# Final combine of the routed and shared expert rows: token-major row layout, part of the sum on the tensor engine, and half-row output stores

A Trainium2 kernel in raw Bass, reviewed for correctness before it was run.

## The reference

~~~python
import jax, jax.numpy as jnp
from jax import lax
import numpy as np
D_MODEL = 1024
BATCH = 1
SEQ = 512
DEPTH = 1
CHUNK = 64
D_MIX = D_MODEL
D_GMLP = D_MIX // 2
GMLP_GROUPS = 4
GMLP_GROUP_DIM = D_GMLP // GMLP_GROUPS
GMLP_BLOCK = 128
D_SB = D_MIX - D_GMLP
SB_HEADS = 8
SB_HEAD_DIM = D_SB // SB_HEADS
SB_QBLOCK = 128
N_EXPERTS = 64
TOP_K = 8
N_GROUPS = 8
TOPK_GROUPS = 4
D_EXPERT = D_MODEL // 4
D_SHARED = D_EXPERT
ROUTED_SCALE = 2.5
EPS = 1e-6
D_IN = 2 * D_GMLP + 3 * D_SB
kernel_name = 'hybrid_gmlp_stickbreak_moe_block'
def rmsnorm(x, g):
    xf = x.astype(jnp.float32)
    y = xf * lax.rsqrt(jnp.mean(xf * xf, axis=-1, keepdims=True) + EPS)
    return (y * g.astype(jnp.float32)).astype(x.dtype)
def layernorm(x, g, b):
    xf = x.astype(jnp.float32)
    mu = jnp.mean(xf, axis=-1, keepdims=True)
    var = jnp.mean(jnp.square(xf - mu), axis=-1, keepdims=True)
    y = (xf - mu) * lax.rsqrt(var + EPS)
    return (y * g.astype(jnp.float32) + b.astype(jnp.float32)).astype(x.dtype)
def gmlp_spatial_gating(u, v, ln_g, ln_b, w_s, b_s):
    B, S, _ = v.shape
    v = layernorm(v, ln_g, ln_b)
    i = jnp.arange(GMLP_BLOCK)
    mask = (i[None, :] // CHUNK) <= (i[:, None] // CHUNK)
    w = jnp.where(mask, w_s, 0.0)
    vb = v.reshape(B, S // GMLP_BLOCK, GMLP_BLOCK, GMLP_GROUPS, GMLP_GROUP_DIM)
    mixed = jnp.einsum('gij,bnjgc->bnigc', w, vb) + b_s.T[None, None, :, :, None]
    return u * mixed.reshape(B, S, D_GMLP)
def stick_breaking_attention(q, k, v):
    S = q.shape[2]
    scale = SB_HEAD_DIM ** -0.5
    outs = []
    for blk in range(S // SB_QBLOCK):
        q0 = blk * SB_QBLOCK
        kv_len = q0 + SB_QBLOCK
        qb = q[:, :, q0:kv_len].astype(jnp.float32)
        kb = k[:, :, :kv_len].astype(jnp.float32)
        vb = v[:, :, :kv_len]
        z = jnp.einsum('bhqd,bhkd->bhqk', qb, kb) * scale
        t = q0 + jnp.arange(SB_QBLOCK)[:, None]
        s = jnp.arange(kv_len)[None, :]
        mask = s < t
        log_1mb = jnp.where(mask, jax.nn.log_sigmoid(-z), 0.0)
        between = lax.cumsum(log_1mb, axis=3, reverse=True) - log_1mb
        a = jnp.where(mask, jnp.exp(jax.nn.log_sigmoid(z) + between), 0.0)
        outs.append(jnp.einsum('bhqk,bhkd->bhqd', a.astype(vb.dtype), vb))
    return jnp.concatenate(outs, axis=2)
def route(h, w_router, router_bias):
    T = h.shape[0]
    scores = jax.nn.sigmoid(h.astype(jnp.float32) @ w_router.astype(jnp.float32))
    biased = scores + router_bias.astype(jnp.float32)
    grouped = biased.reshape(T, N_GROUPS, N_EXPERTS // N_GROUPS)
    group_score = lax.top_k(grouped, 2)[0].sum(-1)
    _, top_groups = lax.top_k(group_score, TOPK_GROUPS)
    group_mask = (top_groups[:, :, None] == jnp.arange(N_GROUPS)[None, None, :]).any(axis=1)
    expert_mask = jnp.repeat(group_mask, N_EXPERTS // N_GROUPS, axis=1)
    masked = jnp.where(expert_mask, biased, -jnp.inf)
    _, idx = lax.top_k(masked, TOP_K)
    w = jnp.take_along_axis(scores, idx, axis=1)
    w = w / jnp.sum(w, axis=-1, keepdims=True) * ROUTED_SCALE
    return jnp.einsum('tk,tke->te', w, jax.nn.one_hot(idx, N_EXPERTS, dtype=jnp.float32))
def moe_ffn(h, w_router, router_bias, w_gate, w_up, w_down, ws_gate, ws_up, ws_down):
    B, S, D = h.shape
    gates = route(h.reshape(B * S, D), w_router, router_bias).reshape(B, S, N_EXPERTS).astype(h.dtype)
    def per_seq(args):
        hs, gs = args
        g = jnp.einsum('sd,edf->sef', hs, w_gate)
        u = jnp.einsum('sd,edf->sef', hs, w_up)
        act = jax.nn.silu(g) * u * gs[:, :, None]
        return jnp.einsum('sef,efd->sd', act, w_down)
    routed = lax.map(per_seq, (h, gates))
    shared = (jax.nn.silu(h @ ws_gate) * (h @ ws_up)) @ ws_down
    return routed + shared
def setup_inputs(seed: int = 0) -> dict:
    key = jax.random.key(seed)
    ks = jax.random.split(key, 24)
    n = lambda k, shape, s: jax.random.normal(k, shape, jnp.float32) * s
    L, D, E, F = DEPTH, D_MODEL, N_EXPERTS, D_EXPERT
    return {
        'x': n(ks[0], (BATCH, SEQ, D), 1.0),
        'c': n(ks[1], (BATCH, D), 1.0),
        'w_ada': n(ks[2], (L, D, 6 * D), 0.5 * D ** -0.5),
        'b_ada': n(ks[3], (L, 6 * D), 0.02),
        'g_pre_mix': 1.0 + n(ks[4], (L, D), 0.02),
        'w_in': n(ks[5], (L, D, D_IN), D ** -0.5),
        'ln_sgu_g': 1.0 + n(ks[6], (L, D_GMLP), 0.02),
        'ln_sgu_b': n(ks[7], (L, D_GMLP), 0.02),
        'w_spatial': n(ks[8], (L, GMLP_GROUPS, GMLP_BLOCK, GMLP_BLOCK), GMLP_BLOCK ** -0.5),
        'b_spatial': 1.0 + n(ks[9], (L, GMLP_GROUPS, GMLP_BLOCK), 0.1),
        'g_branch': 1.0 + n(ks[10], (L, D_MIX), 0.02),
        'w_out': n(ks[11], (L, D_MIX, D), D_MIX ** -0.5),
        'g_post_mix': 1.0 + n(ks[12], (L, D), 0.02),
        'g_pre_ffn': 1.0 + n(ks[13], (L, D), 0.02),
        'w_router': n(ks[14], (L, D, E), D ** -0.5),
        'router_bias': n(ks[15], (L, E), 0.01),
        'w_gate': n(ks[16], (L, E, D, F), D ** -0.5),
        'w_up': n(ks[17], (L, E, D, F), D ** -0.5),
        'w_down': n(ks[18], (L, E, F, D), F ** -0.5),
        'ws_gate': n(ks[19], (L, D, D_SHARED), D ** -0.5),
        'ws_up': n(ks[20], (L, D, D_SHARED), D ** -0.5),
        'ws_down': n(ks[21], (L, D_SHARED, D), D_SHARED ** -0.5),
        'g_post_ffn': 1.0 + n(ks[22], (L, D), 0.02),
    }
def reference(x, c, w_ada, b_ada, g_pre_mix, w_in, ln_sgu_g, ln_sgu_b, w_spatial, b_spatial,
              g_branch, w_out, g_post_mix, g_pre_ffn, w_router, router_bias, w_gate, w_up,
              w_down, ws_gate, ws_up, ws_down, g_post_ffn):
    B, S, D = x.shape
    sc = jax.nn.silu(c)
    for l in range(DEPTH):
        mod = (sc @ w_ada[l] + b_ada[l])[:, None, :]
        sh1, sc1, ga1, sh2, sc2, ga2 = jnp.split(mod, 6, axis=-1)
        h = rmsnorm(x, g_pre_mix[l]) * (1.0 + sc1) + sh1
        proj = h @ w_in[l]
        uv = jax.nn.gelu(proj[..., :2 * D_GMLP])
        u, v = uv[..., :D_GMLP], uv[..., D_GMLP:]
        q, k, vv = jnp.split(proj[..., 2 * D_GMLP:], 3, axis=-1)
        to_heads = lambda t: t.reshape(B, S, SB_HEADS, SB_HEAD_DIM).transpose(0, 2, 1, 3)
        o_sb = stick_breaking_attention(to_heads(q), to_heads(k), to_heads(vv))
        o_sb = o_sb.transpose(0, 2, 1, 3).reshape(B, S, D_SB)
        o_g = gmlp_spatial_gating(u, v, ln_sgu_g[l], ln_sgu_b[l], w_spatial[l], b_spatial[l])
        mixed = jnp.concatenate([rmsnorm(o_g, g_branch[l, :D_GMLP]),
                                 rmsnorm(o_sb, g_branch[l, D_GMLP:])], axis=-1)
        x = x + ga1 * rmsnorm(mixed @ w_out[l], g_post_mix[l])
        h = rmsnorm(x, g_pre_ffn[l]) * (1.0 + sc2) + sh2
        y = moe_ffn(h, w_router[l], router_bias[l], w_gate[l], w_up[l], w_down[l],
                    ws_gate[l], ws_up[l], ws_down[l])
        x = x + ga2 * rmsnorm(y, g_post_ffn[l])
    return x
_drawn_inputs = setup_inputs
def setup_inputs(seed=0):
    import zlib
    import numpy as np
    out = dict(_drawn_inputs(seed))
    spreads = {}
    factors = {'g_pre_mix': 3.143,
     'ln_sgu_g': 6.824,
     'ln_sgu_b': 7.047,
     'g_branch': 4.027,
     'g_post_mix': 3.784,
     'g_post_ffn': 8.0}
    for name, (base, spread) in spreads.items():
        noise = np.random.default_rng([zlib.crc32(name.encode()), seed]).standard_normal(out[name].shape)
        drawn = base * np.exp(spread * noise) if base else spread * noise
        out[name] = __import__('jax').numpy.asarray(drawn.astype(out[name].dtype))
    for name, factor in factors.items():
        out[name] = (out[name] * factor).astype(out[name].dtype)
    return out
~~~

## The kernel before

This version passed the check below.

Parts that the change does not touch are left out, as marked.

~~~python
from contextlib import ExitStack
import concourse.bass as bass
from concourse import mybir
F32 = mybir.dt.float32
F32R = mybir.dt.float32r
BF16 = mybir.dt.bfloat16
I32 = mybir.dt.int32
ALU = mybir.AluOpType
ACT = mybir.ActivationFunctionType
AX_X = mybir.AxisListType.X
P = 128
D = 1024
T = 512
TT = T // P
KD = D // P
KH = KD // 2
WO_RING = 3
DG = 512
GROUPS = 4
HEADS = 8
HD = 64
CHUNK = 64
E = 64
TOPK = 8
EG = 8
EPG = E // EG
TOPG = 4
F = 256
KF = F // P
SCALE_ROUTED = 2.5
EPS = 1e-6
NEG = -1.0e30
BANK = 512
OVER = TOPK * T // P
COLS = E + OVER + 6
VC = 6
NO_ROW = TOPK * T
SLOTS = 2
HC = 1024
DVE_C = 768
def block_kernel(nc, x, c, w_ada, b_ada, g_pre_mix, w_in, ln_sgu_g, ln_sgu_b, w_spatial, b_spatial,
                 g_branch, w_out, g_post_mix, g_pre_ffn, w_router, router_bias, w_gate, w_up,
                 w_down, ws_gate, ws_up, ws_down, g_post_ffn, out):
    with ExitStack() as ctx:
        def sem(name):
            return ctx.enter_context(nc.semaphore(name))
# ... lines 47 to 49 left out
        KB = 1024
# ... lines 51 to 176 left out
        ps = ctx.enter_context(nc.psum_tensor("ps", [P, 8 * BANK], F32))
        def bank(b, n=1):
            return ps[:, b * BANK:(b + n) * BANK]
        h_rows = nc.dram_tensor("h_rows", [T, D], F32, kind="Internal").ap()
        y_rows = nc.dram_tensor("y_rows", [TOPK * T, D], F32, kind="Internal").ap()
# ... lines 182 to 277 left out
        ht_tr = sem("ht_tr")
        hthi_ok = sem("hthi_ok")
        htlo_ok = sem("htlo_ok")
        gu_mm = sem("gu_mm")
        silu_ok = sem("silu_ok")
        act_ok = sem("act_ok")
        at_tr = sem("at_tr")
        actt_ok = sem("actt_ok")
        dn_mm = sem("dn_mm")
        y_ok = sem("y_ok")
        idxs_ok = sem("idxs_ok")
        scattered = [sem(f"scattered{s}") for s in range(SLOTS)]
        slotv_ok = sem("slotv_ok")
        destr_ok = sem("destr_ok")
        y_in = [sem(f"y_in{t}_{g}") for t in range(TT) for g in range(2)]
        ypool_ok = sem("ypool_ok")
        ysum_ok = sem("ysum_ok")
        out_ok = sem("out_ok")
        out_done = sem("out_done")
        ada_v = w_ada.rearrange("(p k) n -> p k n", k=KD)
        win_v = w_in.rearrange("(p k) n -> p k n", k=KD)
        wo_v = w_out.rearrange("(k p) n -> p k n", p=P)
        wg_v = w_gate.rearrange("e (p k) f -> e p (k f)", k=KD)
        wu_v = w_up.rearrange("e (p k) f -> e p (k f)", k=KD)
        wd_v = w_down.rearrange("e (p k) n -> e p (k n)", k=KF)
        y_v = y_rows.rearrange("(r t p) n -> t p r n", r=TOPK, p=P)
        SC1, SH1, GA1, SC2, SH2, GA2 = 1, 0, 2, 4, 3, 5
        def ada_slot(n):
            slots = [m % 3 if m < 9 else m % 2 for m in range(n + 1)]
            same = [m for m in range(n + 1) if slots[m] == slots[n]]
            return slots[n], len(same), same[-2] if len(same) > 1 else None
        CHUNKS = [SC1, SH1, GA1, SC2, SH2, GA2]
        COLG = [DG, 0, 2 * DG, 2 * DG + 512, 2 * DG + 1024]
        PIECES = 2 * len(COLG)
        H1_BANK = [0, 1, 2, 3, 4, 5, 6, 4]
        H2_BANK = [6, 2, 0, 4]
        SH_BANK = [3, 1, 1, 3]
        GU_BANK = [6, 2]
        OV = 2 * BANK
        ZOFF = {3: 0, 2: 512, 0: 896, 1: 1024}
        ZW = {t: P * (t + 1) for t in range(TT)}
        AOFF = {j: ZOFF[TT - 1 - j] for j in range(TT)}
        AW = {j: T - P * j for j in range(TT)}
        ST_X, ST_VS, ST_V, ST_G, ST_S, ST_O = range(6)
        def after(i, s, d):
            n = s + d
            return i + n // 2, n % 2
        def num(i, s):
            return i * 2 + s
        def pair_out(ac, A, ct):
            ac.wait_ge(o_mm, 2 * ct + 2)
            if ct >= 1:
                ac.wait_ge(ss_mm, ct)
            A(sq[:, :], bank(6), ACT.Square)
            A(mixhi[1][:, ct, :], bank(6), ACT.Copy, scale=gb[:, 4 + ct:5 + ct]).then_inc(o_ev, 1)
        block = ctx.enter_context(nc.Block())
        @block.sync
        def _(sp):
            sp.dma_start(c_col[:, :], c.rearrange("(p k) -> p k", k=KD)).then_inc(c_in, 16)
            for n in range(4 * len(CHUNKS)):
                g, q = CHUNKS[n // 4], n % 4
                if n == 2:
                    for t in range(TT):
                        sp.dma_start(xs[:, t, :], x[t * P:(t + 1) * P, :]).then_inc(x_in[t], 16)
                slot, _, before = ada_slot(n)
                if before is not None:
                    sp.wait_ge(ada_used, before + 1)
                if n == 16:
# ... lines 346 to 394 left out
                with sp.Fori(E // 2, m + E // 2) as i:
                    for s in range(SLOTS):
                        e = sp.value_load(eid[0:1, bass.ds(num(i, s), 1)], min_val=0, max_val=E - 1)
                        e_down = sp.value_load(eid[0:1, bass.ds(num(i - 1, s), 1)], min_val=0, max_val=E - 1)
                        refill(i, s, e, e_down)
            for s in range(SLOTS):
                e_down = sp.value_load(eid[0:1, bass.ds(m * 2 + (E - 2 + s), 1)], min_val=0, max_val=E - 1)
                sp.wait_ge(dn_mm, m * 2 + (E - 3 + s))
                load_down(e_down, s)
            for s in range(SLOTS):
                sp.wait_ge(scattered[s], m * 16 + 16 * (E // 2))
            for t in range(TT):
                for g in range(2):
                    sp.dma_start(yall[:, t, 4 * g:4 * g + 4], y_v[t][:, 4 * g:4 * g + 4]).then_inc(y_in[2 * t + g], 16)
            for t in range(TT):
                sp.wait_ge(out_ok, t + 1)
                sp.dma_start(out[t * P:(t + 1) * P, :], xs[:, t, :]).then_inc(out_done, 16)
            sp.wait_ge(out_done, 16 * TT)
        @block.gpsimd
        def _(gp):
            step = [0]
            def then(ins):
                step[0] += 1
                ins.then_inc(pool_step, 1)
                gp.wait_ge(pool_step, step[0])
            last_row, last_routed = gp.to_reg(T - 1), gp.to_reg(NO_ROW - 1)
            def pick(tile, op, fill, pattern, mult, base_=0):
                return gp.affine_select(out=tile, in_=tile, compare_op=op, fill=fill, base=base_,
                                        pattern=pattern, channel_multiplier=mult)
            gp.memset(ones[:, :], 1.0)
            gp.memset(onesb[:, :], 1.0)
            gp.memset(ident[:, :], 0.0)
            gp.memset(identb[:, :], 0.0)
            gp.memset(negmask[:, :], 0.0)
            gp.memset(ustrb[:, :], 1.0)
            gp.iota(iotab[:, :], [[1, P]], base=0, channel_multiplier=0, allow_small_or_imprecise_dtypes=True)
            gp.iota(iot32[:, :], [[1, OVER]], base=0, channel_multiplier=0, allow_small_or_imprecise_dtypes=True)
            gp.iota(eid[:, 0:E], [[1, E]], base=0, channel_multiplier=0)
            then(gp.iota(iote[:, :], [[0, 1]], base=0, channel_multiplier=1, allow_small_or_imprecise_dtypes=True))
            pick(ident[:, :], ALU.not_equal, 1.0, [[-1, P]], 1)
            pick(identb[:, :], ALU.not_equal, 1.0, [[-1, P]], 1)
            pick(negmask[:, :], ALU.is_gt, NEG, [[-1, P]], 1)
# ... lines 437 to 460 left out
            for j in range(2 * KD):
                gp.wait_ge(wohi_ok, j + 1)
                cols = slice((j % 2) * 512, (j % 2 + 1) * 512)
                gp.tensor_tensor(wolo[:, j // 2, cols], woraw[:, j % WO_RING], wohi[:, j // 2, cols].bitcast(F32),
                                 ALU.subtract).then_inc(wolo_ok, 1)
            gp.wait_ge(o_mm, HEADS)
            gp.wait_ge(a_ok, HEADS)
            gp.dma_start(wsgu[:, 0], ws_gate.rearrange("(p k) f -> p k f", k=KD)).then_inc(wsgu_in, 16)
            gp.dma_start(wsgu[:, 1], ws_up.rearrange("(p k) f -> p k f", k=KD)).then_inc(wsgu_in, 16)
            gp.dma_start(wr[:, :, :], w_router.rearrange("(p k) e -> p k e", k=KD)).then_inc(wr_in, 16)
            gp.wait_ge(wo_mm, TT)
            gp.dma_start(wsd[:, :, :], ws_down.rearrange("(p k) n -> p k n", k=KF)).then_inc(wsd_in, 16)
            gp.memset(posb[:, :, E:COLS], -1.0)
            then(gp.memset(vtab[:, :, :, :], 0.0))
            for t in range(TT):
                then(gp.iota(vtab[:, t, :, 0], [[0, COLS]], base=(TT - 1 - t) * P, channel_multiplier=0,
                             allow_small_or_imprecise_dtypes=True))
                then(gp.iota(vtab[:, t, :, 1], [[0, COLS]], base=P, channel_multiplier=-1,
                             allow_small_or_imprecise_dtypes=True))
            gp.sem_inc(const_ok, 1)
            def gather(i, s):
                gp.wait_ge(idx_ok, num(i, s) + 1)
                if not (isinstance(i, int) and i == 0):
                    gp.wait_ge(ht_tr, num(i, s) - 1)
                gp.sem_inc(gather_go, 1)
                gp.indirect_dma_start(out=hg[s][:, :, :].rearrange("p k q -> p (k q)"), out_offset=None,
                                      in_=h_rows, in_offset=bass.IndirectOffsetOnAxis(ap=idxg[s][:, 0:1], axis=0),
                                      bounds_check=last_row, oob_is_err=False).then_inc(gathered[s], 16)
            def scatter(i, s):
                gp.wait_ge(y_ok, num(i, s) + 1)
                gp.wait_ge(idxs_ok, num(i, s) + 1)
                gp.sem_inc(scatter_go, 1)
                gp.indirect_dma_start(out=y_rows, out_offset=bass.IndirectOffsetOnAxis(ap=idxs[s][:, 0:1], axis=0),
                                      in_=ysb[s][:, :], in_offset=None,
                                      bounds_check=last_routed, oob_is_err=False).then_inc(scattered[s], 16)
            def low_rest(i, s, half):
# ... lines 497 to 509 left out
            for half in range(2):
                gp.wait_ge(hi_ok, half + 1)
                cols = slice(half * HC, (half + 1) * HC)
                gp.tensor_tensor(wlo[0][:, :, cols], raw[:, 0, :, cols], whi[:, 0, :, cols].bitcast(F32),
                                 ALU.subtract).then_inc(lo_pool, 1)
            gp.wait_ge(h2_out[0], 16 * TT // 2)
# ... lines 516 to 523 left out
            with gp.If(n > 0):
                with gp.Fori(0, n) as j:
                    e = gp.value_load(eid[0:1, bass.ds(j + E, 1)], min_val=0, max_val=E - 1)
                    gp.tensor_tensor(posb[:, :, bass.ds(j + E, 1)].rearrange("p t b -> p (t b)"),
                                     posb[:, :, bass.ds(e, 1)].rearrange("p t b -> p (t b)"),
                                     offs[:, bass.ds(j, 1)].to_broadcast([P, TT]), ALU.add).then_inc(fill_step, 1)
                    gp.tensor_copy(vtab[:, :, bass.ds(j + E, 1), :].rearrange("p t b v -> p t (b v)"),
                                   vtab[:, :, bass.ds(e, 1), :].rearrange("p t b v -> p t (b v)")).then_inc(fill_step, 1)
            gp.sem_inc(fill_step, 1)
            gp.wait_ge(fill_step, n * 2 + 1)
            gp.sem_inc(fill_ok, 1)
            step_pool(1, 1)
            m = gp.value_load(npair[0:1, 0:1], min_val=0, max_val=OVER // 2)
            with gp.Fori(2, E // 2) as i:
                for s in range(SLOTS):
                    step_pool(i, s)
            with gp.If(m > 0):
                with gp.Fori(E // 2, m + E // 2) as i:
                    for s in range(SLOTS):
                        step_pool(i, s)
            scatter(m + (E // 2 - 2), 1)
            scatter(m + (E // 2 - 1), 0)
            scatter(m + (E // 2 - 1), 1)
            for t in range(TT):
                gp.wait_ge(y_in[2 * t + 1], 16)
                then(gp.tensor_tensor(yall[:, t, 4], yall[:, t, 4], yall[:, t, 5], ALU.add))
                gp.tensor_tensor(yall[:, t, 4], yall[:, t, 4], yall[:, t, 6], ALU.add).then_inc(ypool_ok, 1)
        @block.scalar
        def _(ac):
            A = nc.scalar.activation
            step = [0]
            def then(ins):
                step[0] += 1
                ins.then_inc(a_step, 1)
                ac.wait_ge(a_step, step[0])
            def load(dst, src):
                ac.dma_start(dst, src).then_inc(vec_in, 16)
            def load_row(dst, src):
                ac.dma_start(dst, src).then_inc(row_in, 16)
            load(bsc[:, :], b_ada[SC1 * D:(SC1 + 1) * D].rearrange("(p k) -> p k", k=KD))
            load(bsh[:, :], b_ada[SH1 * D:(SH1 + 1) * D].rearrange("(p k) -> p k", k=KD))
            load(gpm[:, :], g_pre_mix.rearrange("(p k) -> p k", k=KD))
# ... lines 566 to 572 left out
            def take_root(st, c0=0, c1=TT):
                roots[0] += 1
                ac.wait_ge(var_ok, roots[0])
                A(root[:, st, c0:c1], var[:, st, c0:c1], ACT.Sqrt).then_inc(root_ok, 1)
            for t in range(TT):
                ac.wait_ge(x_in[t], 16)
                ins = A(junk[:, :], xs[:, t, :], ACT.Square, accum_out=stat[:, ST_X, t:t + 1])
                ins.then_inc(sumsq, 1) if t == TT - 1 else then(ins)
            take_root(ST_X)
            ac.wait_ge(rs_x_ok, 1)
            for t in range(TT):
                A(z1[:, t].rearrange("p k q -> p q k"), xs[:, t, :].rearrange("p (q k) -> p q k", k=KD),
                  ACT.Copy, scale=rs[:, ST_X, t:t + 1]).then_inc(z_ok, 1)
            def piece_high(i):
                ac.wait_ge(win_in[i % 2], 16 * (i // 2 + 1))
# ... lines 588 to 632 left out
            for t in range(TT):
                ins = A(junk[:, 0:DG], v_sb[:, t, :], ACT.Square, accum_out=stat[:, ST_V, t:t + 1])
                ins.then_inc(sumsq, 1) if t == TT - 1 else then(ins)
            take_root(ST_V)
            evacuate(1)
# ... lines 638 to 648 left out
            for t in range(TT):
                ins = A(junk[:, 0:DG], u_sb[:, t, :], ACT.Square, accum_out=stat[:, ST_G, t:t + 1])
                ins.then_inc(sumsq, 1) if t == TT - 1 else then(ins)
            ac.wait_ge(sumsq, 3)
            evacuate(4)
            take_root(ST_G)
# ... lines 655 to 687 left out
            def shared_rows(t):
                ac.wait_ge(sdn_mm, t + 1)
                A(ysh[t][:, :], bank(4, 2), ACT.Copy).then_inc(sdn_ev, 1)
            def high(i, s, half):
                if half == 0:
# ... lines 693 to 696 left out
                cols = slice(half * HC, (half + 1) * HC)
                A(whi[:, s, :, cols], raw[:, s, :, cols], ACT.Copy).then_inc(hi_ok, 1)
            def branch_g(t):
                ac.wait_ge(wo_mm, t + 1)
# ... lines 701 to 705 left out
                b0 = (t % 2) * 4
                A(o_sb[:, t % 2, :], bank(b0, 2), ACT.Copy, scale=rs[:, ST_G, t:t + 1]).then_inc(wo_a, 1)
            def squares_s(t):
                ac.wait_ge(wo_o, t + 1)
                A(junk[:, :], o_sb[:, t % 2, :], ACT.Square, accum_out=stat[:, ST_S, t:t + 1]).then_inc(sumsq, 1)
            def squares_o(t):
                ac.wait_ge(wo_x, t + 1)
                A(junk[:, :], xs[:, t, :], ACT.Square, accum_out=stat[:, ST_O, t:t + 1]).then_inc(sumsq, 1)
            def rows_out(t):
                ac.wait_ge(h2_tr, t + 1)
# ... lines 716 to 740 left out
            for t in range(TT):
# ... lines 742 to 744 left out
                if t >= 1:
                    take_root(ST_O, t - 1, t)
                squares_s(t)
                take_root(ST_S, t, t + 1)
                if t == TT - 1:
                    rows_out(2)
                squares_o(t)
            take_root(ST_O, TT - 1, TT)
            shared_silu(0)
            high(0, 0, 0)
# ... lines 755 to 776 left out
                for s in range(SLOTS):
                    step_act(i, s, 3)
            ac.wait_ge(over_ok, 1)
            m = ac.value_load(npair[0:1, 0:1], min_val=0, max_val=OVER // 2)
            with ac.If(m > 0):
                with ac.Fori(E // 2, m + E // 2) as i:
                    for s in range(SLOTS):
                        step_act(i, s, 3)
            last = m + (E // 2 - 1)
            y_out(m + (E // 2 - 2), 1)
            act_rows(last, 0)
            silu(last, 1)
            y_out(last, 0)
            act_rows(last, 1)
            y_out(last, 1)
            for t in range(TT):
                ac.wait_ge(ysum_ok, t + 1)
                A(junk[:, :], yall[:, t, 0, :], ACT.Square, accum_out=stat[:, ST_S, t:t + 1]).then_inc(sumsq, 1)
                take_root(ST_S, t, t + 1)
        @block.tensor
        def _(pe):
            mm = pe.matmul
            def transpose(o, i):
                return pe.transpose(o, i, ident[:, :])
            pe.wait_ge(const_ok, 1)
            pe.wait_ge(z_ok, TT)
            def h1_transposes(k):
                for t in range(TT):
                    ins = transpose(bank(H1_BANK[k])[:, t * P:(t + 1) * P], z1[:, t, k, :])
                ins.then_inc(h1_tr, 1)
            for k in range(KD - 1):
                h1_transposes(k)
            for ch in range(2):
                pe.wait_ge(acc_ok, ch + 1)
                cols = acc[:, ch, :].rearrange("p (q k) -> p k q", k=KD)
                for k in range(KD):
                    ins = mm(ps[:, 7 * BANK + ch * KD + k:7 * BANK + ch * KD + k + 1], cols[:, k, :],
                             ones[:, 0:1], start=True, stop=True)
                ins.then_inc(mod_mm, 1)
            pe.wait_ge(h1_act, H1_BANK[KD - 1] + 1)
            h1_transposes(KD - 1)
            def modulation_row(ch):
                pe.wait_ge(acc_ok, ch + 1)
                if ch > 2:
                    pe.wait_ge(row_ok, ch - 2)
                for hf in range(2):
                    ins = mm(bank(6 + hf), ones[:, :], acc[:, ch % 2, hf * 512:(hf + 1) * 512],
                             start=True, stop=True)
                ins.then_inc(mod_mm, 1)
            def project(i):
# ... lines 827 to 831 left out
                for m in range(4):
                    if h == 0 and g >= 1:
                        pe.wait_ge(proj_ev, 4 * (g - 1) + m + 1)
                    for k in range(KH):
                        wh, wl = wphi[:, i % 2, k, :], wplo[:, i % 2, k, :]
                        hh, hl = h1hi[:, KH * h + k, :], h1lo[:, KH * h + k, :]
                        for n, (w, x_) in enumerate(((wh, hh), (wl, hh), (wh, hl))):
                            if g in (2, 3):
                                st, mv = w[:, m * P:(m + 1) * P], x_
                            else:
                                st, mv = x_[:, m * P:(m + 1) * P], w
                            ins = mm(bank(m), st, mv, start=(h == 0 and k == 0 and n == 0),
                                     stop=(h == 1 and k == KH - 1 and n == 2))
                    ins.then_inc(proj_mm, 1)
# ... lines 846 to 1089 left out
            pe.wait_ge(ext_ok, 1)
            mm(ps[0:E, OV + 1:OV + 2], ustrb[0:E, 0:E], extb[:, :], start=True, stop=True)
            mm(ps[0:1, OV + 2:OV + 3], extb[:, :], onesb[0:E, 0:1], start=True, stop=True).then_inc(start_mm, 1)
            rows_in(0, 1)
            pe.wait_ge(selx_ok, 1)
            mm(ps[0:1, OV + 64:OV + 64 + OVER], iote[:, :], selx[:, :], start=True, stop=True)
            mm(ps[:, OV + 128:OV + 128 + OVER], ones[0:E, :], jm[:, :], start=True, stop=True).then_inc(over_mm, 1)
            indices(1, 1)
            gate_up(0, 0, 0, KD)
            pe.wait_ge(over_ok, 1)
            block_pe(0, 1)
            with pe.Fori(1, E // 2) as i:
                for s in range(SLOTS):
                    block_pe(i, s)
            m = pe.value_load(npair[0:1, 0:1], min_val=0, max_val=OVER // 2)
            with pe.If(m > 0):
                with pe.Fori(E // 2, m + E // 2) as i:
                    for s in range(SLOTS):
                        block_pe(i, s)
            acts_tr(m + (E // 2 - 1), 1)
            down(m + (E // 2 - 1), 1)
        @block.vector
        def _(v):
            V = nc.vector
            step = [0]
            def then(ins):
                step[0] += 1
                ins.then_inc(v_step, 1)
                v.wait_ge(v_step, step[0])
            sums = [0]
            vars_ = [0]
            def factor(st, width, c0=0, c1=TT, src=None, wait=True):
                if wait:
                    sums[0] += 1
                    v.wait_ge(sumsq, sums[0])
                vv_, rr, r = var[:, st, c0:c1], root[:, st, c0:c1], rs[:, st, c0:c1]
                V.tensor_scalar(vv_, stat[:, st, c0:c1] if src is None else src, 1.0 / width, EPS,
                                ALU.mult, ALU.add).then_inc(var_ok, 1)
                vars_[0] += 1
# ... lines 1129 to 1135 left out
            def weigh_piece(n):
# ... lines 1137 to 1141 left out
                for r in range(2):
                    k = 2 * q + r
                    src = ada[slot][:, r, :]
                    if k == 0:
                        ins = V.tensor_scalar(acc[:, ch % 2, :], src, sc_col[:, 0:1], None, ALU.mult)
                    else:
                        ins = V.scalar_tensor_tensor(out=acc[:, ch % 2, :], in0=src, scalar=sc_col[:, k:k + 1],
                                                     in1=acc[:, ch % 2, :], op0=ALU.mult, op1=ALU.add)
                    if r == 0:
                        then(ins)
                    else:
                        ins.then_inc(ada_used, 1)
                        v.wait_ge(ada_used, n + 1)
# ... lines 1155 to 1206 left out
            for i in range(2, PIECES):
# ... lines 1208 to 1231 left out
                if i == 4:
                    factor(ST_V, DG)
                    for t in range(TT):
# ... lines 1235 to 1237 left out
                        ins = V.tensor_tensor(v_sb[:, t, :], v_sb[:, t, :], lnb[:, :], ALU.add)
                        ins.then_inc(vn_ok, 1) if t == TT - 1 else then(ins)
                weigh_piece(2 * i + 4)
                weigh_piece(2 * i + 5)
# ... lines 1242 to 1264 left out
            then(V.tensor_reduce(stat[:, ST_X, :],
                                 ps[:, 7 * BANK:7 * BANK + 16].rearrange("p (t c) -> p t c", t=TT), AX_X, ALU.add))
            factor(ST_X, DG, wait=False)
            v.sem_inc(rs_sb_ok, 1)
            def project_out(t):
# ... lines 1270 to 1273 left out
            def residual(t):
                o = o_sb[:, t % 2, :]
                factor(ST_S, D, t, t + 1)
                then(V.scalar_tensor_tensor(out=o, in0=o, scalar=rs[:, ST_S, t:t + 1], in1=ga1[:, :],
                                            op0=ALU.mult, op1=ALU.mult))
                V.tensor_tensor(xs[:, t, :], xs[:, t, :], o, ALU.add).then_inc(wo_x, 1)
            def second_norm(t):
                o = o_sb[:, t % 2, :]
# ... lines 1282 to 1325 left out
            then(V.tensor_reduce(gm[:, :, :], gcmp[:, :, :, :], AX_X, ALU.add))
            then(V.tensor_scalar(gm[:, :, :], gm[:, :, :], float(TOPG), None, ALU.is_lt))
            shared_act(1)
            gmb = gm[:, :, :].unsqueeze(3).to_broadcast([P, TT, EG, EPG])
# ... lines 1330 to 1338 left out
                ins = V.match_replace(picked[:, t, :], top8[:, t, :], masked[:, t, :], 3.0e38)
            then(ins)
            then(V.tensor_tensor(sel[:, :, :], picked[:, :, :], masked[:, :, :], ALU.not_equal))
            V.tensor_copy(selb[:, :, :], sel[:, :, :]).then_inc(sel_ok, 1)
            then(V.tensor_tensor(gates[:, :, 0:E], scores[:, :, :], sel[:, :, :], ALU.mult))
            then(V.tensor_reduce(wsum[:, :], gates[:, :, 0:E], AX_X, ALU.add))
            then(V.reciprocal(wsum[:, :], wsum[:, :]))
            for t in range(TT):
                ins = V.tensor_scalar(gates[:, t, 0:E], gates[:, t, 0:E], wsum[:, t:t + 1], SCALE_ROUTED,
                                      ALU.mult, ALU.mult)
            then(ins)
            for t in range(TT):
                ins = V.tensor_tensor_scan(rank[:, t, :], ones[:, 0:E], sel[:, t, :], 0.0, ALU.mult, ALU.add)
            then(ins)
            then(V.tensor_tensor(rank[:, :, :], rank[:, :, :], sel[:, :, :], ALU.subtract))
            then(V.tensor_scalar(rank[:, :, :], rank[:, :, :], -float(T), float((TOPK - 1) * T), ALU.mult, ALU.add))
            v.wait_ge(const_ok, 2)
            V.tensor_copy(vtab[:, :, 0:E, 2], rank[:, :, :])
            for part_ in range(3):
                then(V.tensor_copy(vtab[:, :, 0:E, 3 + part_], gates[:, :, :]))
                if part_ < 2:
                    then(V.tensor_tensor(gates[:, :, :], gates[:, :, :], vtab[:, :, 0:E, 3 + part_], ALU.subtract))
            v.wait_ge(cnt_mm, 1)
            then(V.scalar_tensor_tensor(out=posm[:, :, :],
                                        in0=ps[:, 7 * BANK:7 * BANK + TT * E].rearrange("p (t e) -> p t e", t=TT),
                                        scalar=1.0, in1=sel[:, :, :], op0=ALU.add, op1=ALU.mult))
            then(V.tensor_scalar(posb[:, :, 0:E], posm[:, :, :], -1.0, None, ALU.add))
            def over_count():
                v.wait_ge(count_mm, 1)
                cnt = ps[0:E, OV:OV + 1]
                then(V.tensor_scalar(ext[:, 0:1], cnt, 128.5, None, ALU.is_gt))
                for lim in (256.5, 384.5):
                    then(V.scalar_tensor_tensor(out=ext[:, 0:1], in0=cnt, scalar=lim, in1=ext[:, 0:1],
                                                op0=ALU.is_gt, op1=ALU.add))
                V.tensor_copy(extb[:, :], ext[:, 0:1]).then_inc(ext_ok, 1)
            def over_select():
                v.wait_ge(start_mm, 1)
                then(V.tensor_copy(ext[:, 1:2], ps[0:E, OV + 1:OV + 2]))
                then(V.tensor_copy(nover[:, :], ps[0:1, OV + 2:OV + 3]))
                then(V.tensor_scalar(npair[:, :], nover[:, :], 1.0, None, ALU.add))
                then(V.tensor_scalar(npair[:, :], npair[:, :], 1, None, ALU.logical_shift_right))
                then(V.tensor_scalar(tmp32[:, :], iot32[:, :], ext[:, 1:2], None, ALU.subtract))
                then(V.tensor_scalar(selx[:, :], tmp32[:, :], 0.0, None, ALU.is_ge))
                then(V.scalar_tensor_tensor(out=selx[:, :], in0=tmp32[:, :], scalar=ext[:, 0:1], in1=selx[:, :],
                                            op0=ALU.is_lt, op1=ALU.mult))
                then(V.scalar_tensor_tensor(out=jm[:, :], in0=tmp32[:, :], scalar=1.0, in1=selx[:, :],
                                            op0=ALU.add, op1=ALU.mult))
                V.tensor_scalar(jm[:, :], jm[:, :], -float(P), None, ALU.mult).then_inc(selx_ok, 1)
            def over_tables():
                v.wait_ge(over_mm, 1)
                V.tensor_copy(offs[:, :], ps[:, OV + 128:OV + 128 + OVER])
                V.tensor_copy(eid[:, E:E + OVER], ps[0:1, OV + 64:OV + 64 + OVER]).then_inc(over_ok, 1)
            def col(tile, b):
                if isinstance(b, int):
                    return tile[:, b:b + 1]
                return tile[:, bass.ds(b, 1)]
            def onehot(i, s):
                b = num(i, s)
                src = vtab[:, :, b, :] if isinstance(b, int) else \
                    vtab[:, :, bass.ds(b, 1), :].rearrange("p t b v -> p t (b v)")
                V.tensor_copy(vcur[:, :, :], src)
                for t in range(TT):
                    pcol = posb[:, t, b:b + 1] if isinstance(b, int) else posb[:, t, bass.ds(b, 1)]
                    ins = V.tensor_scalar(s_onehot[:, t, :], iotab[:, :], pcol, None, ALU.is_equal)
                ins.then_inc(onehot_ok, 1)
            def tables(i, s):
                b = num(i, s)
                v.wait_ge(idx_mm, b + 1)
                if not (isinstance(i, int) and i == 0):
                    v.wait_ge(gathered[s], i * 16)
                both = slotv[:, :, b] if isinstance(b, int) else slotv[:, :, bass.ds(b, 1)].rearrange("p a b -> p (a b)")
                V.tensor_reduce(both, ps[:, 7 * BANK:7 * BANK + VC].rearrange("p (a c) -> p a c", a=2),
                                AX_X, ALU.add).then_inc(slotv_ok, 1)
                v.wait_ge(slotv_ok, b + 1)
                V.tensor_scalar(col(destr, b), both[:, 0:1], -1.0, float(NO_ROW), ALU.mult, ALU.add)\
                 .then_inc(destr_ok, 1)
                v.wait_ge(destr_ok, b + 1)
                V.tensor_scalar(idxg[s][:, :], col(destr, b), NO_ROW | (T - 1), None, ALU.bitwise_and)\
                 .then_inc(idx_ok, 1)
            def low(i, s, half):
                v.wait_ge(hi_ok, num(i, s) * 2 + (half + 1))
                c0, c1 = half * HC, half * HC + DVE_C
                V.tensor_tensor(wlo[s][:, :, c0:c1], raw[:, s, :, c0:c1], whi[:, s, :, c0:c1].bitcast(F32),
                                ALU.subtract).then_inc(lo_dve, 1)
            def times_up(i, s):
                v.wait_ge(silu_ok, num(i, s) + 1)
                gate_ = slotv[:, 1, num(i, s):num(i, s) + 1] if isinstance(i, int) else slotv[:, 1, bass.ds(num(i, s), 1)]
                V.scalar_tensor_tensor(out=act_s[:, :, :].rearrange("p k q -> p q k"),
                                       in0=sg[:, :].rearrange("p (q k) -> p q k", k=KF), scalar=gate_,
                                       in1=bank(GU_BANK[s])[:, F:2 * F].rearrange("p (q k) -> p q k", k=KF),
                                       op0=ALU.mult, op1=ALU.mult).then_inc(act_ok, 1)
            def ht_low(i, s):
                v.wait_ge(hthi_ok, num(i, s) + 1)
                V.tensor_tensor(htlo[s][:, :, :], bank(0, 2).rearrange("p (k q) -> p k q", k=KD),
                                hthi[s][:, :, :].bitcast(F32), ALU.subtract).then_inc(htlo_ok, 1)
            def rows_of(i, s):
                if not (isinstance(i, int) and i == 0):
                    v.wait_ge(scattered[s], i * 16)
                V.tensor_copy(idxs[s][:, :], col(destr, num(i, s))).then_inc(idxs_ok, 1)
            def step_dve(i, s, late=True):
                if late:
# ... lines 1440 to 1462 left out
            for b in range(3, 6):
                step_dve(b // 2, b % 2)
            v.wait_ge(fill_ok, 1)
            with v.Fori(3, E // 2) as i:
                for s in range(SLOTS):
                    step_dve(i, s)
            m = v.value_load(npair[0:1, 0:1], min_val=0, max_val=OVER // 2)
            with v.If(m > 0):
                with v.Fori(E // 2, m + E // 2) as i:
                    for s in range(SLOTS):
                        step_dve(i, s)
            rows_of(m + (E // 2 - 2), 1)
            times_up(m + (E // 2 - 1), 1)
            rows_of(m + (E // 2 - 1), 0)
            rows_of(m + (E // 2 - 1), 1)
            for t in range(TT):
                v.wait_ge(y_in[2 * t], 16)
                then(V.tensor_tensor(yall[:, t, 0, :], yall[:, t, 0, :], ysh[t][:, :], ALU.add))
                for r in (1, 2, 3, 7, 4):
                    if r == 7:
                        v.wait_ge(y_in[2 * t + 1], 16)
                    if r == 4:
                        v.wait_ge(ypool_ok, t + 1)
                    ins = V.tensor_tensor(yall[:, t, 0, :], yall[:, t, 0, :], yall[:, t, r, :], ALU.add)
                    ins.then_inc(ysum_ok, 1) if r == 4 else then(ins)
                factor(ST_S, D, t, t + 1)
                then(V.scalar_tensor_tensor(out=yall[:, t, 0, :], in0=yall[:, t, 0, :], scalar=rs[:, ST_S, t:t + 1],
                                            in1=ga2[:, :], op0=ALU.mult, op1=ALU.mult))
                V.tensor_tensor(xs[:, t, :], xs[:, t, :], yall[:, t, 0, :], ALU.add).then_inc(out_ok, 1)
_INS = ['x', 'c', 'w_ada', 'b_ada', 'g_pre_mix', 'w_in', 'ln_sgu_g', 'ln_sgu_b', 'w_spatial', 'b_spatial',
        'g_branch', 'w_out', 'g_post_mix', 'g_pre_ffn', 'w_router', 'router_bias', 'w_gate', 'w_up',
        'w_down', 'ws_gate', 'ws_up', 'ws_down', 'g_post_ffn']
def kernel(**inputs):
    import numpy as _np
    import concourse.bacc as _bacc
    from concourse import mybir as _mybir
    from concourse.bass_utils import run_bass_kernel_spmd as _run
    nc = _bacc.Bacc("TRN2", target_bir_lowering=False, num_devices=1)
    arrays, args = {}, []
    for name in _INS:
        a = _np.ascontiguousarray(inputs[name])
        a = a.reshape(a.shape[1:])
        arrays[f"in_{name}_dram"] = a
        args.append(nc.dram_tensor(f"in_{name}_dram", a.shape, _mybir.dt.from_np(a.dtype),
                                   kind="ExternalInput").ap())
    args.append(nc.dram_tensor("out_0_dram", (T, D), _mybir.dt.float32, kind="ExternalOutput").ap())
# ... lines 1509 to 1512 left out
~~~

## The change

The change shortens the tail of the kernel, where each token's eight routed rows and its shared row are summed, normalised and added to the residual. `y_rows` becomes token-major, so each partition loads four contiguous rows, and the token index is recovered from the destination row with a shift by three. The tensor engine accumulates the shared row and four routed rows in PSUM through identity matmuls, while the vector engine adds the others and then the PSUM part. The gain multiply is taken off the path behind the root, the Sqrt table is touched early, and the output leaves in halves.

~~~diff
--- before.py
+++ after.py
@@ -289,9 +289,10 @@
         scattered = [sem(f"scattered{s}") for s in range(SLOTS)]
         slotv_ok = sem("slotv_ok")
         destr_ok = sem("destr_ok")
         y_in = [sem(f"y_in{t}_{g}") for t in range(TT) for g in range(2)]
-        ypool_ok = sem("ypool_ok")
+        ypart_mm = sem("ypart_mm")
+        root_set = sem("root_set")
         ysum_ok = sem("ysum_ok")
         out_ok = sem("out_ok")
         out_done = sem("out_done")
         ada_v = w_ada.rearrange("(p k) n -> p k n", k=KD)
@@ -299,9 +300,9 @@
         wo_v = w_out.rearrange("(k p) n -> p k n", p=P)
         wg_v = w_gate.rearrange("e (p k) f -> e p (k f)", k=KD)
         wu_v = w_up.rearrange("e (p k) f -> e p (k f)", k=KD)
         wd_v = w_down.rearrange("e (p k) n -> e p (k n)", k=KF)
-        y_v = y_rows.rearrange("(r t p) n -> t p r n", r=TOPK, p=P)
+        y_v = y_rows.rearrange("(t p r) n -> t p r n", r=TOPK, p=P)
         SC1, SH1, GA1, SC2, SH2, GA2 = 1, 0, 2, 4, 3, 5
         def ada_slot(n):
             slots = [m % 3 if m < 9 else m % 2 for m in range(n + 1)]
             same = [m for m in range(n + 1) if slots[m] == slots[n]]
@@ -312,8 +313,10 @@
         H1_BANK = [0, 1, 2, 3, 4, 5, 6, 4]
         H2_BANK = [6, 2, 0, 4]
         SH_BANK = [3, 1, 1, 3]
         GU_BANK = [6, 2]
+        Y_BANK = [0, 2, 6, 0]
+        Y_PE, Y_DVE = (0, 1, 2, 4), (5, 6, 7)
         OV = 2 * BANK
         ZOFF = {3: 0, 2: 512, 0: 896, 1: 1024}
         ZW = {t: P * (t + 1) for t in range(TT)}
         AOFF = {j: ZOFF[TT - 1 - j] for j in range(TT)}
@@ -406,11 +409,13 @@
             for t in range(TT):
                 for g in range(2):
                     sp.dma_start(yall[:, t, 4 * g:4 * g + 4], y_v[t][:, 4 * g:4 * g + 4]).then_inc(y_in[2 * t + g], 16)
             for t in range(TT):
-                sp.wait_ge(out_ok, t + 1)
-                sp.dma_start(out[t * P:(t + 1) * P, :], xs[:, t, :]).then_inc(out_done, 16)
-            sp.wait_ge(out_done, 16 * TT)
+                for hf in range(2):
+                    cols = slice(hf * 512, (hf + 1) * 512)
+                    sp.wait_ge(out_ok, 2 * t + hf + 1)
+                    sp.dma_start(out[t * P:(t + 1) * P, cols], xs[:, t, cols]).then_inc(out_done, 16)
+            sp.wait_ge(out_done, 16 * 2 * TT)
         @block.gpsimd
         def _(gp):
             step = [0]
             def then(ins):
@@ -472,11 +477,11 @@
             gp.dma_start(wsd[:, :, :], ws_down.rearrange("(p k) n -> p k n", k=KF)).then_inc(wsd_in, 16)
             gp.memset(posb[:, :, E:COLS], -1.0)
             then(gp.memset(vtab[:, :, :, :], 0.0))
             for t in range(TT):
-                then(gp.iota(vtab[:, t, :, 0], [[0, COLS]], base=(TT - 1 - t) * P, channel_multiplier=0,
+                then(gp.iota(vtab[:, t, :, 0], [[0, COLS]], base=(TT - 1 - t) * P * TOPK, channel_multiplier=0,
                              allow_small_or_imprecise_dtypes=True))
-                then(gp.iota(vtab[:, t, :, 1], [[0, COLS]], base=P, channel_multiplier=-1,
+                then(gp.iota(vtab[:, t, :, 1], [[0, COLS]], base=P * TOPK, channel_multiplier=-TOPK,
                              allow_small_or_imprecise_dtypes=True))
             gp.sem_inc(const_ok, 1)
             def gather(i, s):
                 gp.wait_ge(idx_ok, num(i, s) + 1)
@@ -543,12 +548,8 @@
                         step_pool(i, s)
             scatter(m + (E // 2 - 2), 1)
             scatter(m + (E // 2 - 1), 0)
             scatter(m + (E // 2 - 1), 1)
-            for t in range(TT):
-                gp.wait_ge(y_in[2 * t + 1], 16)
-                then(gp.tensor_tensor(yall[:, t, 4], yall[:, t, 4], yall[:, t, 5], ALU.add))
-                gp.tensor_tensor(yall[:, t, 4], yall[:, t, 4], yall[:, t, 6], ALU.add).then_inc(ypool_ok, 1)
         @block.scalar
         def _(ac):
             A = nc.scalar.activation
             step = [0]
@@ -788,11 +789,13 @@
             silu(last, 1)
             y_out(last, 0)
             act_rows(last, 1)
             y_out(last, 1)
+            A(root[:, ST_O, 0:1], ones[:, 0:1], ACT.Sqrt).then_inc(root_set, 1)
+            ac.wait_ge(root_set, 1)
             for t in range(TT):
                 ac.wait_ge(ysum_ok, t + 1)
-                A(junk[:, :], yall[:, t, 0, :], ACT.Square, accum_out=stat[:, ST_S, t:t + 1]).then_inc(sumsq, 1)
+                A(junk[:, :], yall[:, t, 3, :], ACT.Square, accum_out=stat[:, ST_S, t:t + 1]).then_inc(sumsq, 1)
                 take_root(ST_S, t, t + 1)
         @block.tensor
         def _(pe):
             mm = pe.matmul
@@ -1107,8 +1110,22 @@
                     for s in range(SLOTS):
                         block_pe(i, s)
             acts_tr(m + (E // 2 - 1), 1)
             down(m + (E // 2 - 1), 1)
+            def part_sum(t):
+                b0 = Y_BANK[t]
+                terms = [ysh[t][:, :]] + [yall[:, t, r, :] for r in Y_PE]
+                for n, rows in enumerate(terms):
+                    if n == 1:
+                        pe.wait_ge(y_in[2 * t], 16)
+                    if n == len(terms) - 1:
+                        pe.wait_ge(y_in[2 * t + 1], 16)
+                    for hf in range(2):
+                        ins = mm(bank(b0 + hf), ident[:, :], rows[:, hf * 512:(hf + 1) * 512],
+                                 start=(n == 0), stop=(n == len(terms) - 1))
+                ins.then_inc(ypart_mm, 1)
+            for t in range(TT):
+                part_sum(t)
         @block.vector
         def _(v):
             V = nc.vector
             step = [0]
@@ -1350,11 +1367,10 @@
             for t in range(TT):
                 ins = V.tensor_tensor_scan(rank[:, t, :], ones[:, 0:E], sel[:, t, :], 0.0, ALU.mult, ALU.add)
             then(ins)
             then(V.tensor_tensor(rank[:, :, :], rank[:, :, :], sel[:, :, :], ALU.subtract))
-            then(V.tensor_scalar(rank[:, :, :], rank[:, :, :], -float(T), float((TOPK - 1) * T), ALU.mult, ALU.add))
             v.wait_ge(const_ok, 2)
-            V.tensor_copy(vtab[:, :, 0:E, 2], rank[:, :, :])
+            V.tensor_scalar(vtab[:, :, 0:E, 2], rank[:, :, :], -1.0, None, ALU.mult)
             for part_ in range(3):
                 then(V.tensor_copy(vtab[:, :, 0:E, 3 + part_], gates[:, :, :]))
                 if part_ < 2:
                     then(V.tensor_tensor(gates[:, :, :], gates[:, :, :], vtab[:, :, 0:E, 3 + part_], ALU.subtract))
@@ -1412,9 +1428,9 @@
                 v.wait_ge(slotv_ok, b + 1)
                 V.tensor_scalar(col(destr, b), both[:, 0:1], -1.0, float(NO_ROW), ALU.mult, ALU.add)\
                  .then_inc(destr_ok, 1)
                 v.wait_ge(destr_ok, b + 1)
-                V.tensor_scalar(idxg[s][:, :], col(destr, b), NO_ROW | (T - 1), None, ALU.bitwise_and)\
+                V.tensor_scalar(idxg[s][:, :], col(destr, b), 3, None, ALU.logical_shift_right)\
                  .then_inc(idx_ok, 1)
             def low(i, s, half):
                 v.wait_ge(hi_ok, num(i, s) * 2 + (half + 1))
                 c0, c1 = half * HC, half * HC + DVE_C
@@ -1474,22 +1490,27 @@
             rows_of(m + (E // 2 - 2), 1)
             times_up(m + (E // 2 - 1), 1)
             rows_of(m + (E // 2 - 1), 0)
             rows_of(m + (E // 2 - 1), 1)
-            for t in range(TT):
+            def add_rows(t):
+                y = yall[:, t, 3, :]
                 v.wait_ge(y_in[2 * t], 16)
-                then(V.tensor_tensor(yall[:, t, 0, :], yall[:, t, 0, :], ysh[t][:, :], ALU.add))
-                for r in (1, 2, 3, 7, 4):
-                    if r == 7:
-                        v.wait_ge(y_in[2 * t + 1], 16)
-                    if r == 4:
-                        v.wait_ge(ypool_ok, t + 1)
-                    ins = V.tensor_tensor(yall[:, t, 0, :], yall[:, t, 0, :], yall[:, t, r, :], ALU.add)
-                    ins.then_inc(ysum_ok, 1) if r == 4 else then(ins)
+                v.wait_ge(y_in[2 * t + 1], 16)
+                for r in Y_DVE:
+                    then(V.tensor_tensor(y, y, yall[:, t, r, :], ALU.add))
+                v.wait_ge(ypart_mm, t + 1)
+                V.tensor_tensor(y, y, bank(Y_BANK[t], 2), ALU.add).then_inc(ysum_ok, 1)
+                v.wait_ge(ysum_ok, t + 1)
+                then(V.tensor_tensor(yall[:, t, 0, :], y, ga2[:, :], ALU.mult))
+            def rows_done(t):
                 factor(ST_S, D, t, t + 1)
-                then(V.scalar_tensor_tensor(out=yall[:, t, 0, :], in0=yall[:, t, 0, :], scalar=rs[:, ST_S, t:t + 1],
-                                            in1=ga2[:, :], op0=ALU.mult, op1=ALU.mult))
-                V.tensor_tensor(xs[:, t, :], xs[:, t, :], yall[:, t, 0, :], ALU.add).then_inc(out_ok, 1)
+                for hf in range(2):
+                    cols = slice(hf * 512, (hf + 1) * 512)
+                    V.scalar_tensor_tensor(out=xs[:, t, cols], in0=yall[:, t, 0, cols], scalar=rs[:, ST_S, t:t + 1],
+                                           in1=xs[:, t, cols], op0=ALU.mult, op1=ALU.add).then_inc(out_ok, 1)
+            for t in range(TT):
+                add_rows(t)
+                rows_done(t)
 _INS = ['x', 'c', 'w_ada', 'b_ada', 'g_pre_mix', 'w_in', 'ln_sgu_g', 'ln_sgu_b', 'w_spatial', 'b_spatial',
         'g_branch', 'w_out', 'g_post_mix', 'g_pre_ffn', 'w_router', 'router_bias', 'w_gate', 'w_up',
         'w_down', 'ws_gate', 'ws_up', 'ws_down', 'g_post_ffn']
 def kernel(**inputs):
~~~

## The check

The check is the build for the chip, then a run in the instruction-level simulator with its race detector on. The run must end, and the outputs must be finite and agree with the reference within bounds. The ways it can end:

A. it passes
B. a data race: two accesses to the same memory (SBUF, PSUM or DRAM) that nothing orders, a PSUM bank conflict among them
C. a semaphore race: a wait that different increments can meet, or an increment or clear that is not ordered with a wait and can change what the wait sees
D. deadlock or hang: instructions wait on each other for ever, whether the build finds the cycle, the simulator stops, or the run times out
E. NaN or inf turns up in an output or on the way
F. wrong values: finite, but they differ from the reference by more than the check allows
G. a read of memory that was never written or still holds another tile's data, or an access out of bounds
H. the build refuses the kernel: no space, an operand or instruction that the hardware rules do not allow, or a check of the builder such as low-precision accumulation
I. the chip stops the program with an error

## The review, before the run

**Row numbering: safe.** The three index columns sum to (3−t)·1024 + 1024 − 8p − rank. `destr` is 4096 minus that, which is 8·(128t+p) + rank and matches `"(t p r) n -> t p r n"`. A shift by 3 gives the token. An empty slot gives row 4096 and token 512, both above their bounds (4095 and 511), so both are skipped. The table values are multiples of 1024, 8·(1..128) and 0..−7 for selected entries. All are exact even if the table is bf16. The rank write keeps its wait on `const_ok` and its place before later `then` steps.

**Semaphore counts: safe.**
- `out_ok` rises twice per t. The store waits for `2 * t + hf + 1`, and the last wait is 16·8 = 128 over eight stores.
- `sumsq`, `var_ok` and `root_ok` keep one step per t.
- `root_set` and `ypart_mm` each have one incrementing engine.
- `ypool_ok` is removed with both of its sides.

**`yall`: safe.** The tensor engine reads r = 0, 1, 2, 4, each behind `y_in[2 * t]` or `y_in[2 * t + 1]`. Vector writes r = 3 in place and overwrites r = 0 only after `v.wait_ge(ypart_mm, t + 1)`. ScalarE reads r = 3 behind `ysum_ok`. Every one of the 4096 rows is scattered, so the zeros of the identity meet no NaN.

**First use of the PSUM banks: safe as far as shown.** `part_sum(0..2)` writes banks 0–1, 2–3 and 6–7.
- The last `acts_tr` should wait for the final `times_up`, and the last `down` for the final `act_rows`.
- Those stand after all loop work on VectorE and ScalarE, including any look-ahead reads of banks 0–1 and 7.
- Banks 4–5, where the last down product probably sits for `y_out`, are avoided.
- The parts that would confirm the look-ahead and the down banks are left out of the listing.

**Second use of banks 0–1: least trusted.** `Y_BANK = [0, 2, 6, 0]` sends t = 3 back to the banks of t = 0.
- The reader of the first contents is vector, in `V.tensor_tensor(y, y, bank(Y_BANK[t], 2), ALU.add)`, which raises `ysum_ok` to 1.
- The next writer is `part_sum(3)`. Its n = 0 matmuls take `ysh[3]` with `start=True` and have no wait before them.
- The waits that the tensor engine has passed by then are `y_in[0]` to `y_in[5]`. SP issues all eight of those loads in a row after the `scattered` waits, without looking at vector.
- `ypart_mm` runs only from tensor to vector. The tensor engine never waits on `ysum_ok` or any other vector event in the tail.

So nothing orders vector's read of banks 0–1 for t = 0 before the overwrite for t = 3. The later `y_in[6]` wait stands at n = 1, after the overwrite, and is a DMA event that says nothing of vector.

In time the loads probably hold the tensor engine back. Each moves 2 MiB, several microseconds, and `part_sum(2)` needs the sixth, while vector needs only four adds after the second. The values would then likely come out right, but that is timing and not an order. An overlap would also break the Trainium skill's PSUM page, which forbids two engines in one bank and quadrant at once. A `pe.wait_ge(ysum_ok, 1)` before `part_sum(3)` would close it.

**Operands and numerics.** Each matmul is 512 fp32 columns, one bank. The two halves accumulate in different banks, so neither `start` clears the other. The reordered fp32 sum is harmless. `ysh` being fp32 is assumed. In-place `xs` updates are elementwise.

A 9%, B 83%, C 1%, D 1%, E 1%, F 2%, G 1%, H 2%, I 0%

Forecast: B

## The result

The version failed with a data race.

~~~text
PsumBankConflict: PSUM bank conflict (core 0): PE WRITE(ps) and the earlier DVE READ(ps) both use PSUM bank 0, partitions 0-31, and nothing orders them: the earlier instruction is DVE instruction #1230 and engine PE is only synchronized with DVE instructions through #1226. Two engines may not access one 2048-byte PSUM bank within the same 32-partition quadrant at the same time, reads included and whether or not their bytes overlap (here partitions 0-127 on DVE and 0-127 on PE): the bank is one single-ported RAM per partition and the hardware does not arbitrate. On trn2 the NEFF runs to completion and NRT reports TRAINIUM_NC_ERROR_TYPE_PSUM_COLLISION (NRT_EXEC_COMPLETED_WITH_ERR, code 1004), a colliding read can return corrupted data and a colliding Activation or DVE write is mostly dropped; measured for every pairing of a PE write, an Activation read or write and a DVE read or write in one block, clean across quadrants and across banks. Order the two with a semaphore wait, or put them on different banks. (neuron-cc's scheduler fences such pairs, in a pass concourse does not run; Tile serializes the accesses to each PSUM bank.)
Prior Instruction I-4604 : DVE TensorTensor wait:S[ypart_mm]>=1 out=[dt.float32@yall_54_set+3072:[[32768, 128], [1, 1024]]] in=[dt.float32@yall_54_set+3072:[[32768, 128], [1, 1024]], dt.float32@ps_set:[[4096, 128], [1, 1024]]] op=AluOpType.add  update:S[ysum_ok]++1
Current Instruction I-3358 :  PE Matmult out=[dt.float32@ps_set:[[4096, 128], [1, 512]]] in=[dt.float32@ysh3_133_set:[[1024, 128], [1, 512]], dt.float32@ident_119_set:[[128, 128], [1, 128]]] start_tensor_calc=True stop_tensor_calc=False tile_size=(128, 128) tile_position=(0, 0) 
~~~

## The repair

A later version passed the same check. Against the failing version:

~~~diff
--- before.py
+++ after.py
@@ -1107,18 +1107,20 @@
             m = pe.value_load(npair[0:1, 0:1], min_val=0, max_val=OVER // 2)
             with pe.If(m > 0):
                 with pe.Fori(E // 2, m + E // 2) as i:
                     for s in range(SLOTS):
                         block_pe(i, s)
             acts_tr(m + (E // 2 - 1), 1)
             down(m + (E // 2 - 1), 1)
             def part_sum(t):
                 b0 = Y_BANK[t]
+                if t == TT - 1:
+                    pe.wait_ge(ysum_ok, 1)
                 terms = [ysh[t][:, :]] + [yall[:, t, r, :] for r in Y_PE]
                 for n, rows in enumerate(terms):
                     if n == 1:
                         pe.wait_ge(y_in[2 * t], 16)
                     if n == len(terms) - 1:
                         pe.wait_ge(y_in[2 * t + 1], 16)
                     for hf in range(2):
                         ins = mm(bank(b0 + hf), ident[:, :], rows[:, hf * 512:(hf + 1) * 512],
                                  start=(n == 0), stop=(n == len(terms) - 1))
~~~

## Why

**The lines.** `Y_BANK = [0, 2, 6, 0]` gives token tile 0 and token tile 3 the same pair of PSUM banks, 0 and 1. The vector engine takes the tile 0 sum out with `V.tensor_tensor(y, y, bank(Y_BANK[t], 2), ALU.add).then_inc(ysum_ok, 1)`. `part_sum(3)` later writes the pair again, and its first two matmuls, for `n == 0`, have no wait of their own in `part_sum(3)`.

**The two instructions in the message.** The earlier one is a vector `TensorTensor` with `wait:S[ypart_mm]>=1`, output at `yall` offset 3072, PSUM input at offset 0 and `S[ysum_ok]++1`. A token tile of `yall` holds 8·1024 = 8192 elements per partition, so offset 3072 is t = 0, r = 3, the `y` of `add_rows(0)`. Its 1024 PSUM columns are banks 0 and 1.

The later one is a `Matmult` with `ysh3` as an operand, `start_tensor_calc=True` and `stop_tensor_calc=False`, writing 512 columns from PSUM offset 0. That is `part_sum(3)`, n = 0, hf = 0, the first overwrite of bank 0.

**Why nothing orders them.** In program order the tensor engine runs `part_sum(0)`, `(1)`, `(2)`, `(3)`. Before the reported matmul its waits in the tail are `y_in[0]` to `y_in[5]`. Those semaphores are raised by loads that SP issues in a row after the `scattered` waits, without consulting the vector engine's tail.

The loads do carry some vector order. Each last `rows_of` raises `idxs_ok`, the scatter waits for it, SP waits for `scattered`, and the load follows. This fits the message that PE is synchronized with DVE only through #1226 while the read is #1230. The read is the fourth vector data instruction after the last `rows_of` copy (three `Y_DVE` adds, then the PSUM add), so #1226 is that copy if the message numbers only such instructions; it does not say how it numbers.

`ypart_mm` is raised by the tensor engine and waited on by the vector engine, so it orders the first write before the read. No event in the failing version went the other way, from that read to the second write.

**The repair.** The added lines are `if t == TT - 1:` and `pe.wait_ge(ysum_ok, 1)`. `ysum_ok` is raised only by the vector engine's PSUM adds, one per token tile in order, so the value 1 means that the tile 0 read has completed. The wait stands before the first matmul of `part_sum(3)`, ahead of every overwrite of banks 0 and 1.

It adds no cycle of waits. The tile 0 read needs `ypart_mm` at 1, which `part_sum(0)` raises earlier in the tensor engine's order.

This cures the fault, since the wait is on the reader itself. The repair changes nothing else, and the later version passed. So the row renumbering, the shift by three, the half-row stores and the first use of the three bank pairs stand as written.

**Not settled.** The runs do not show whether the read and the write overlapped in time or whether the failing version's values would have been wrong. The message reports the lack of an order, not a bad number.

## On a chip

It can do harm if the two accesses overlap: the Trainium skill's PSUM page says that a TensorE write and a VectorE read in one bank and quadrant raise a collision error (status 1004) and that the read can return wrong data. Even without an exact overlap, an overwrite that came first would lose tile 0's partial sum. How often the timing on a chip would allow either is not shown.

## The review in hindsight

The review named the cause and chose the right letter. The deciding step was to list what the tensor engine had already waited for when it reached `part_sum(3)`: "`y_in[0]` to `y_in[5]`", followed by "The tensor engine never waits on `ysum_ok` or any other vector event in the tail." It kept likely timing apart from order, and its proposed `pe.wait_ge(ysum_ok, 1)` is the wait that the repair adds.

One phrase goes too far. It calls the `y_in[6]` wait "a DMA event that says nothing of vector". Through `scattered` and `idxs_ok` the loads do order the last `rows_of` copies, which fits the message's "synchronized with DVE instructions through #1226". That order stops before the tile 0 read, so the conclusion stands.

## What to carry to other kernels

When a bank table names a PSUM bank twice, check both directions: the writer's signal to the reader, and a signal from the reader back to the next writer. List the waits that the second writer has passed before its first matmul, the `start=True` one included, and look for one whose signal could only be raised once the reader had completed its read. A wait on DMA loads that probably take long enough is not such an order, and on PSUM two engines in one bank and quadrant at the same time are a fault even when both only read.
